# A change to a kernel

A Trainium2 kernel in Tile. Each change is traced through the code before it is run; then its result is given, and at the end why.

## The inputs

From the reference program:

~~~python
D_MODEL = 2048
BATCH = 1
SEQ = 512
DEPTH = 1
D_HGRN = D_MODEL // 2
HGRN_HEAD_DIM = 128
HGRN_HEADS = D_HGRN // HGRN_HEAD_DIM
D_POOL = D_MODEL - D_HGRN
POOL_WINDOWS = (2, 4, 8, 16)
POOL_GROUPS = len(POOL_WINDOWS)
POOL_GROUP_DIM = D_POOL // POOL_GROUPS
D_MIX = D_HGRN + D_POOL
D_IN = 4 * D_HGRN + D_POOL
D_FF = ((8 * D_MODEL // 3 + 255) // 256) * 256
CONV_WIDTH = 3
CHUNK = 64
N_MOD = 6
EPS = 1e-6
kernel_name = 'hymba_style_hgrn2_pool_hybrid'
_drawn_inputs = setup_inputs
def setup_inputs(seed: int = 0):
    key = jax.random.key(seed)
    ks = jax.random.split(key, 17)
    f32 = jnp.float32
    def nrm(k, shape, scale):
        return jax.random.normal(k, shape, f32) * scale
    def gain(k, shape):
        return 1.0 + 0.02 * jax.random.normal(k, shape, f32)
    return {
        'x': nrm(ks[0], (BATCH, SEQ, D_MODEL), 1.0),
        'c': nrm(ks[1], (BATCH, D_MODEL), 1.0),
        'ada_w': nrm(ks[2], (DEPTH, D_MODEL, N_MOD * D_MODEL), 0.5 * D_MODEL ** -0.5),
        'ada_b': nrm(ks[3], (DEPTH, N_MOD * D_MODEL), 0.01),
        'mix_norm_g': gain(ks[4], (DEPTH, D_MODEL)),
        'w_in': nrm(ks[5], (DEPTH, D_MODEL, D_IN), D_MODEL ** -0.5),
        'hgrn_lower_bounds': nrm(ks[6], (DEPTH, D_HGRN), 0.1),
        'hgrn_norm_g': gain(ks[7], (DEPTH, HGRN_HEAD_DIM)),
        'pool_w': nrm(ks[8], (DEPTH, POOL_GROUPS, POOL_GROUP_DIM, POOL_GROUP_DIM), POOL_GROUP_DIM ** -0.5),
        'pool_scale': gain(ks[9], (DEPTH, D_POOL)),
        'w_out': nrm(ks[10], (DEPTH, D_MIX, D_MODEL), D_MIX ** -0.5),
        'ffn_norm_g': gain(ks[11], (DEPTH, D_MODEL)),
        'w_up': nrm(ks[12], (DEPTH, D_MODEL, 2 * D_FF), D_MODEL ** -0.5),
        'conv_w': nrm(ks[13], (DEPTH, CONV_WIDTH, D_FF), CONV_WIDTH ** -0.5),
        'conv_b': nrm(ks[14], (DEPTH, D_FF), 0.01),
        'w_down': nrm(ks[15], (DEPTH, D_FF, D_MODEL), D_FF ** -0.5),
        'final_norm_g': gain(ks[16], (D_MODEL,)),
    }
def setup_inputs(seed=0):
    import zlib
    import numpy as np
    out = dict(_drawn_inputs(seed))
    spreads = {}
    factors = {'ada_b': 4.686,
     'mix_norm_g': 8.0,
     'hgrn_norm_g': 28.116,
     'pool_scale': 24.282,
     'ffn_norm_g': 23.299,
     'conv_b': 64.0,
     'final_norm_g': 8.374}
    for name, (base, spread) in spreads.items():
        noise = np.random.default_rng([zlib.crc32(name.encode()), seed]).standard_normal(out[name].shape)
        drawn = base * np.exp(spread * noise) if base else spread * noise
        out[name] = jnp.asarray(drawn.astype(out[name].dtype))
    for name, factor in factors.items():
        out[name] = (out[name] * factor).astype(out[name].dtype)
    return out
~~~

## The kernel

This version passes the check below. Parts that the changes do not touch are left out, as marked.

~~~python
from contextlib import ExitStack
from functools import partial
import concourse.bass as bass
import concourse.tile as tile
from concourse import mybir
from concourse._compat import with_exitstack
F32 = mybir.dt.float32
F32R = mybir.dt.float32r
U8 = mybir.dt.uint8
AF = mybir.ActivationFunctionType
ALU = mybir.AluOpType
P = 128
T = 512
KT = 16
NH = 8
NCH = T // P
NJ = 44
NP0 = 3
SD = (7, 7, 6)
JD = (4,)
NSP = sum(SD)
NDS = 16 * sum(JD[:-1]) // 8
EPS = 1e-6
LEVELS = (1, 2, 4, 8, 16, 32, 64)
MASKED = (1, 2, 4, 8, 16)
U = 1024
BORD = list(range(16))
PLU = ((16, 16), (19, 19), (16, 16), (16, 48), (16, 16), (13, 13), (16, 16))
C_G1, C_AB, C_G2, C_FG = 0, 16, 112, 128
C_LB, C_NG, C_PS, C_CW, C_CB = 144, 152, 153, 161, 293
C_ID, C_IC, C_N = 337, 465, 481
@with_exitstack
def trunk_kernel(ctx: ExitStack, tc: tile.TileContext, x, c, ada, w_in, w_qft, pool_w, w_out, w_up, w_ds, w_dn, cst, msk, out):
    nc = tc.nc
    V, A, G, E = nc.vector, nc.scalar, nc.gpsimd, nc.tensor
    cp = ctx.enter_context(tc.tile_pool(name="cp", bufs=1))
    sp = ctx.enter_context(tc.tile_pool(name="sp", bufs=1))
    tp = ctx.enter_context(tc.tile_pool(name="tp", bufs=73))
    rp = ctx.enter_context(tc.tile_pool(name="rp", bufs=9))
    wp = ctx.enter_context(tc.tile_pool(name="wp", bufs=3))
    dp = ctx.enter_context(tc.tile_pool(name="dp", bufs=2, space=bass.MemoryType.DRAM))
    pm = ctx.enter_context(tc.tile_pool(name="pm", bufs=4, space=bass.MemoryType.PSUM))
    ph = ctx.enter_context(tc.tile_pool(name="ph", bufs=4, space=bass.MemoryType.PSUM))
    def tt(dt=F32, n=T):
        return tp.tile([P, T], dt, tag="t", name="t")[:, :n]
    def th():
        return sp.tile([P, 256], F32, tag="th", bufs=6, name="th")
    def mm_ps():
        return pm.tile([P, T], F32, tag="mm", name="mm")
    def sm_ps():
        return ph.tile([P, T], F32, tag="sm", name="sm")
    cs = cp.tile([P, C_N], F32, name="cs")
    mk = cp.tile([P, len(MASKED) * 256], U8, name="mk")
    ident = cs[:, C_ID:C_ID + P]
    eps = cp.tile([P, 1], F32, name="eps")
    V.memset(eps, EPS)
    ones_m = cp.tile([P, P], F32, name="ones_m")
    V.memset(ones_m, 1.0 / (P * KT))
    ones_h = cp.tile([P, P], F32, name="ones_h")
    V.memset(ones_h, 1.0 / (P * P))
    ca = [rp.tile([P, U], F32, tag="raw", name="ca") for _ in range(2)]
    for i in range(2):
        nc.sync.dma_start(ca[i], c[:, i * U:(i + 1) * U].partition_broadcast(P))
    for i in range(2):
        A.activation(ca[i], ca[i], AF.Silu)
    lbt = cp.tile([P, NH], F32, name="lbt")
    oml = cp.tile([P, NH], F32, name="oml")
    lp = cp.tile([P, NH], F32, name="lp")
    lr = cp.tile([P, NH], F32, name="lr")
    lraw = cs[:, C_LB:C_LB + NH]
    def exp_ln_table():
        tc.keep_in_program_order(A.preload_act_table_set("natural_log_exp_and_others"))
    exp_ln_table()
    mods = [cp.tile([P, KT], F32, name=f"mod{i}") for i in range(6)]
    def gemv_load(src):
        rs = [rp.tile([P, U], F32, tag="raw", name="raw") for _ in range(2)]
        for i, r in enumerate(rs):
            nc.sync.dma_start(r, src[:, i * U:(i + 1) * U])
        return rs
    def gemv(src, vec, rs=None):
        a = sp.tile([P, 2], F32, tag="acc", bufs=4, name="acc")
        for i, r in enumerate(rs or gemv_load(src)):
            V.scalar_tensor_tensor(out=r, in0=r, scalar=1.0, in1=vec[i], op0=ALU.mult, op1=ALU.mult,
                                   accum_out=a[:, i:i + 1])
        return a
    def ada_tile(m, k, rows=None):
        a = gemv(ada[m * KT + k], ca, rows and rows.pop(k))
        if (m, k) == (1, 0):
            nc.sync.dma_start(cs, cst)
        b = cs[:, C_AB + m * KT + k:C_AB + m * KT + k + 1]
        V.scalar_tensor_tensor(out=mods[m][:, k:k + 1], in0=a[:, 0:1], scalar=a[:, 1:2], in1=b,
                               op0=ALU.add, op1=ALU.add)
    def split_weights(r, n, place=(0, 0)):
        w = wp.tile([P, 2 * U + P], F32R, tag="w", name="w")
        a, b = place
        b += 64 * (b < a)
        h, l = w[:, a:a + n], w[:, U + b:U + b + n]
        A.copy(h, r)
        V.tensor_tensor(l, r, h.bitcast(F32), op=ALU.subtract)
        return h, l
    class Stream:
        def __init__(self, aps, ahead, prep):
            self.aps, self.ahead, self.prep = aps, ahead, prep
            self.raw, self.hl, self.nr, self.np, self.i = {}, {}, 0, 0, -1
        def load(self, upto):
            while self.nr < len(self.aps) and self.nr <= upto:
                r = rp.tile([P, U], F32, tag="raw", name="raw")
                nc.sync.dma_start(r, self.aps[self.nr])
                self.raw[self.nr] = r
                self.nr += 1
        def get(self):
            self.i += 1
            n = (self.i + self.prep) // 2
            self.load(n + self.ahead)
            while self.np < len(self.aps) and self.np <= n:
                self.hl[self.np] = split_weights(self.raw.pop(self.np), U)
                self.np += 1
            u, half = divmod(self.i, 2)
            h, l = self.hl[u] if half == 0 else self.hl.pop(u)
            sl = slice(half * T, (half + 1) * T)
            return h[:, sl], l[:, sl]
    def mm3(o, wH, wL, mH, mL, start, stop):
        E.matmul(o, wH, mH, start=start, stop=False)
        E.matmul(o, wH, mL, start=False, stop=False)
        E.matmul(o, wL, mH, start=False, stop=stop)
    def rstd_of(ps, n=T):
        r = tt(n=n)
        A.activation(r, ps, AF.Ln, bias=eps)
        A.activation(r, r, AF.Exp, scale=-0.5)
        return r
    def hl_tiles():
        return (tp.tile([P, T], F32R, tag="t", name="hh"), tp.tile([P, T], F32R, tag="t", name="hl"))
    def split_scaled(src, sc):
        h, l = hl_tiles()
        A.activation(h, src, AF.Copy, scale=sc)
        V.scalar_tensor_tensor(out=l, in0=src, scalar=sc, in1=h.bitcast(F32), op0=ALU.mult, op1=ALU.subtract)
        return h, l
    def split_shifted(src, sh):
        h, l = hl_tiles()
        A.activation(h, src, AF.Identity, bias=sh)
        V.scalar_tensor_tensor(out=l, in0=src, scalar=sh, in1=h.bitcast(F32), op0=ALU.add, op1=ALU.subtract)
        return h, l
    def split(src, pool=False):
        h, l = hl_tiles()
        A.copy(h, src)
        (G if pool else V).tensor_tensor(l, src, h.bitcast(F32), op=ALU.subtract)
        return h, l
    def sumsq(ssa, k, t, eng):
        if k == 0:
            A.activation(ssa, t, AF.Square)
        else:
            s = tt(n=t.shape[-1])
            A.activation(s, t, AF.Square)
            eng.tensor_tensor(ssa, ssa, s, op=ALU.add)
    units = [w_in[i] for i in range(80)] + [w_out[2 * f + i] for i in range(2) for f in range(KT)]
    units += [w_up[j, q] for j in range(NP0) for q in range(4)]
    st = Stream(units, ahead=0, prep=2)
    accs = [mm_ps() for _ in range(4)] + [sm_ps() for _ in range(4)]
    xs, hs = [], []
    ssa = tt()
    a1 = cp.tile([P, KT], F32, name="a1")
    for k in range(KT):
        ada_tile(1, k)
        xt = tt()
        nc.sync.dma_start(xt, x[k])
        V.scalar_tensor_tensor(out=a1[:, k:k + 1], in0=mods[1][:, k:k + 1], scalar=1.0, in1=cs[:, C_G1 + k:C_G1 + k + 1],
                               op0=ALU.add, op1=ALU.mult)
        sumsq(ssa, k, xt, V)
        xs.append(xt)
        hs.append(split_scaled(xt, a1[:, k:k + 1]))
        for f in range(8):
            if f % 4 == 0:
                wH, wL = st.get()
            sl = slice((f % 4) * P, (f % 4 + 1) * P)
            mm3(accs[f], wH[:, sl], wL[:, sl], hs[k][0], hs[k][1], k == 0, k == KT - 1)
    st.ahead, st.prep = 1, 3
    mf = tt(n=len(MASKED) * 64)
    nc.sync.dma_start(mf, msk)
    for i in range(len(MASKED)):
        G.tensor_copy(mk[:, i * 256:(i + 1) * 256].rearrange("p (n c) -> p n c", n=NCH),
                      mf[:, i * 64:(i + 1) * 64].unsqueeze(1).broadcast_to([P, NCH, 64]))
    V.tensor_tensor(lp, lraw, lraw, op=ALU.subtract)
    A.activation(lp, lp, AF.Exp)
    V.reciprocal(lr, lp)
    V.tensor_tensor(lp, lp, lr, op=ALU.mult)
    V.tensor_tensor(lbt, lp, lp, op=ALU.subtract)
    V.tensor_scalar(lbt, lbt, 0.0, 1.0, ALU.max, ALU.min)
# ... lines 188 to 205 left out
    biases = cp.tile([P, KT + 2 * NP0], F32, name="biases")
    ngs = cp.tile([P, 1], F32, name="ngs")
    V.tensor_scalar(ngs, cs[:, C_NG:C_NG + 1], float(P) ** -0.5, None, ALU.mult)
    def log_sig(z):
        a = tt()
        A.activation(a, z, AF.Abs)
        A.activation(a, a, AF.Exp, scale=-1.0)
        A.activation(a, a, AF.Ln, bias=1.0)
        V.scalar_tensor_tensor(out=a, in0=z, scalar=0.0, in1=a, op0=ALU.min, op1=ALU.subtract)
        return a
    def silu_batch(items):
        for z, b in items:
            tc.keep_in_program_order(A.activation(z, z, AF.Silu, bias=b))
        exp_ln_table()
    def bias_col(f):
        b = BORD.index(f)
        return biases[:, b:b + 1]
    def biased(f):
        z = raw_z.pop(f)
        if f < KT:
            V.tensor_scalar(z, z, bias_col(f), None, ALU.add)
        return z
    def zi(hd, f):
        return 2 * hd + f + (hd >= 4) * 8
    def have(hd, f):
        i = zi(hd, f)
        return nbias[0] > BORD.index(i) if i < KT else i in raw_z
    def fin_q(hd):
        if hd % 2 == 0:
            items = []
            for i in range(2):
                f = zi(hd + i, 0)
                qs[hd + i] = raw_z.pop(f)
                items.append((qs[hd + i], bias_col(f) if f < KT else 0.0))
            silu_batch(items)
        A.activation(qs[hd], qs[hd], AF.Copy, scale=oml[:, hd:hd + 1])
    def fin_f(hd):
        z = biased(zi(hd, 1))
        m = log_sig(z)
        r = tt()
        V.tensor_tensor(r, m, z, op=ALU.subtract)
        kk = tt()
        A.activation(kk, r, AF.Exp)
        A.activation(z, z, AF.Exp, scale=-1.0)
        A.activation(z, z, AF.Ln, scale=lbt[:, hd:hd + 1], bias=1.0)
        V.tensor_tensor(m, m, z, op=ALU.add)
        ks[hd], lfs[hd], rs[hd] = kk, m, r
    def chunks(t):
        return t.rearrange("p (n t) -> p n t", n=NCH)
    def hgrn(hd):
# ... lines 256 to 263 left out
        X = {}
        sls = [slice(n * P, (n + 1) * P) for n in range(NCH)]
        def vw(t, h):
            return t.rearrange("p (b u h) -> p b u h", u=2, h=h)
        def cw(t, h):
            return t[:, :256].rearrange("p (b h) -> p b h", h=h)
        def diag_pe():
            X["d"] = d = sm_ps()
            for sl in sls:
                E.matmul(d[:, sl], kk[:, sl], q[:, sl], start=True, stop=True)
        def diag_cp():
            X["sc"] = sc = tt()
            V.tensor_tensor(chunks(sc), chunks(X.pop("d")), ident.unsqueeze(1).broadcast_to([P, NCH, P]), op=ALU.mult)
# ... lines 277 to 280 left out
            def ends(u):
                return cv[:, :, u, h - 1:h].broadcast_to([P, nb, h])
# ... lines 283 to 307 left out
        def lev_cp(li):
            h = LEVELS[li]
            s, sc = X.pop(("s", li)), X["sc"]
            if h in MASKED:
                V.copy_predicated(vw(sc, h)[:, :, 1, :], cw(mk[:, li * 256:(li + 1) * 256], h), cw(s, h))
            else:
                w = 2 * h
                for b in range(P // w):
                    src = s[b * w:b * w + h, :256].rearrange("p (n b h) -> p n b h", n=NCH, h=h)[:, :, b, :]
                    A.copy(chunks(sc[b * w:b * w + h])[:, :, b * w + h:b * w + w], src)
        def fin_vec():
            ce = chunks(c_)
            X["el"] = el = sp.tile([P, NCH], F32, tag="el", bufs=4, name="el")
            A.activation(el, ce[:, :, P - 1], AF.Exp)
            X["kd"] = r_
            A.activation(r_, r_, AF.Exp)
            A.activation(c_, c_, AF.Exp)
            V.tensor_tensor(q, q, c_, op=ALU.mult)
        def kt_pe():
            kd = X.pop("kd")
            X["kp"] = kp = sm_ps()
            for n in range(NCH - 1):
                E.transpose(kp[:, sls[n]], kd[:, sls[n]], ident)
        def kt_cp():
            X["kT"] = kT = tt()
            A.copy(kT[:, :3 * P], X.pop("kp")[:, :3 * P])
        def s_pe():
            kT, v = X.pop("kT"), vs[hd // 4]
            X["dS"] = dS = sm_ps()
            for n in range(NCH - 1):
                E.matmul(dS[:, sls[n]], kT[:, sls[n]], v[n][:, f0:f0 + P], start=True, stop=True)
        def s_cp():
            dS, el = X.pop("dS"), X.pop("el")
            X["S"] = S = tt()
            A.copy(S[:, sls[0]], dS[:, sls[0]])
            for n in range(1, NCH - 1):
                V.scalar_tensor_tensor(out=S[:, sls[n]], in0=S[:, sls[n - 1]], scalar=el[:, n:n + 1], in1=dS[:, sls[n]],
                                       op0=ALU.mult, op1=ALU.add)
        def o_pe():
            S, sc, v = X.pop("S"), X.pop("sc"), vs[hd // 4]
            X["o"] = o = sm_ps()
            for n in range(NCH):
                E.matmul(o[:, sls[n]], v[n][:, f0:f0 + P], sc[:, sls[n]], start=True, stop=n == 0)
                if n:
                    E.matmul(o[:, sls[n]], S[:, sls[n - 1]], q[:, sls[n]], start=False, stop=True)
        def o_cp():
            o = X.pop("o")
            X["sq"] = sq = tt()
            A.activation(sq, o, AF.Square)
            X["y"] = y = tt()
            A.activation(y, o, AF.Copy, scale=ngs)
        def n_pe():
            X["n"] = nrm = sm_ps()
            E.matmul(nrm, ones_h, X.pop("sq"), start=True, stop=True)
        def n_cp():
            y = X.pop("y")
            V.tensor_tensor(y, y, rstd_of(X.pop("n")), op=ALU.mult)
            ys[hd] = y
        def nop():
            pass
# ... lines 368 to 383 left out
    def fin_u(ui):
# ... lines 385 to 397 left out
        hd_ = sp.tile([P, 16], F32, tag="uh", bufs=2, name="uh")
        V.tensor_tensor(hd_[:, :w - 1], p[:, :w - 1], cs[:, C_IC:C_IC + w - 1], op=ALU.mult)
        V.scalar_tensor_tensor(out=p, in0=p, scalar=1.0 / w, in1=b, op0=ALU.mult, op1=ALU.subtract)
# ... lines 401 to 403 left out
        V.tensor_tensor(l, p, h.bitcast(F32), op=ALU.subtract)
        pooled[ui] = (h, l)
        yield
    POOLW = (2, 4, 8, 16)
    def pool_all():
        for gi in range(4):
# ... lines 410 to 413 left out
            r = rp.tile([P, U], F32, tag="raw", name="raw")
# ... lines 415 to 436 left out
    def pump(n=1):
        for _ in range(n):
            i = 0
            while i < len(bg):
                r = next(bg[i], None)
                if r is None:
                    bg.pop(i)
                elif r:
                    i += 1
                else:
                    break
    pq = []
    def pump_pool():
        while pq:
            try:
                next(pq[0])
                break
            except StopIteration:
                pq.pop(0)
    def bcast_vec(m):
        ps = sm_ps()
        E.transpose(ps[:KT, :P], m, ident)
        row = sp.tile([KT, P], F32, tag="row", bufs=2, name="row")
        A.copy(row, ps[:KT, :P])
        d = dp.tile([KT, P], F32, tag="dv", name="dv")
# ... lines 462 to 464 left out
        for i in range(2):
            r = rp.tile([P, U], F32, tag="raw", name="sb")
# ... lines 467 to 469 left out
    def bias_all():
        sb = bcast_vec(mods[0])
        yield
        for f in range(KT):
            a = gemv(w_qft[f], sb)
            V.tensor_tensor(biases[:, f:f + 1], a[:, 0:1], a[:, 1:2], op=ALU.add)
            nbias[0] += 1
            yield
    def std_tile(srcs, o, side=None):
        n = len(srcs)
        for k in range(n):
            if k % 4 == 0:
                wH, wL = st.get()
            sl = slice((k % 4) * P, (k % 4 + 1) * P)
            mm3(o, wH[:, sl], wL[:, sl], srcs[k][0], srcs[k][1], k == 0, k == n - 1)
            if side is not None and k % 4 == 3:
                side()
    adaq = [(0, k) for k in range(KT)]
    def mk_side(pumps=0.0, adas=0.0, bgs=0.0, pools=0.0):
        acc = [0.0, 0.0, 0.0, 0.0]
        def f():
            for i, (r, fn) in enumerate(((pumps, pump), (adas, ada_next), (bgs, lambda: next(bgen, None)), (pools, pump_pool))):
                acc[i] += r
                while acc[i] >= 1:
                    acc[i] -= 1
                    fn()
        return f
    def ada_next():
        if adaq:
            ada_tile(*adaq.pop(0))
    def x_scale():
        for k in range(KT):
            V.scalar_tensor_tensor(out=xs[k], in0=xs[k], scalar=a1[:, k:k + 1], in1=rb0, op0=ALU.mult, op1=ALU.mult)
            yield
# ... lines 504 to 506 left out
    def resplit1():
        for k in range(len(hs_new), len(hs_new) + 4):
            hs_new.append(split_shifted(xs[k], mods[0][:, k:k + 1]))
# ... lines 510 to 516 left out
        V.tensor_tensor(z, o, rb0, op=ALU.mult)
# ... lines 518 to 523 left out
    def proj_i(g, side):
# ... lines 525 to 535 left out
        for n in range(NCH):
            t = tt()
            A.copy(t, o[n])
            vs[g].append(t)
    bg += [hgrn(hd) for hd in range(4)]
    proj_i(0, mk_side(pumps=0.5, bgs=0.4))
    pq += [pool_all()]
    sd = mk_side(pumps=0.75, adas=0.25, bgs=0.32, pools=0.5)
    for f in range(8, 16):
        o = mm_ps()
        std_tile(hs, o, side=sd)
        z = tt()
        A.copy(z, o)
        raw_z[f + 8] = z
        if f % 2:
            bg.append(hgrn(f // 2))
    proj_i(1, mk_side(pumps=0.75, adas=0.5, pools=0.5))
    for _ in bgen:
# ... lines 554 to 556 left out
    for hd in range(8):
        o = mm_ps()
        std_tile(hs, o, side=sd)
        t = tt()
        A.copy(t, o)
        gs.append(t)
    while pq:
        pump_pool()
    x1 = []
    hs = [split(ys.pop(k)) for k in range(NH, 2 * NH)]
    sd = mk_side(pumps=1, adas=0.5)
    def gate_silu():
        silu_batch([(t, 0.0) for t in gs])
    def gate_y():
        for hd in range(8):
            if hd in ys and gs[hd] is not None:
                V.tensor_tensor(ys[hd], ys[hd], gs[hd], op=ALU.mult)
                gs[hd] = None
    for f in range(KT):
        xr = tt()
        nc.sync.dma_start(xr, x[f])
        o = mm_ps()
        std_tile(hs, o, side=sd)
        V.scalar_tensor_tensor(out=xr, in0=o, scalar=mods[2][:, f:f + 1], in1=xr, op0=ALU.mult, op1=ALU.add)
        x1.append(xr)
        if f == 3:
            gate_silu()
        if f > 3:
            gate_y()
    while bg:
        pump()
        gate_y()
    hs = [split(ys.pop(k)) for k in range(NH)]
    while len(adaq) > KT:
        ada_next()
    a2 = cp.tile([P, KT], F32, name="a2")
    V.scalar_tensor_tensor(out=a2, in0=mods[4], scalar=1.0, in1=cs[:, C_G2:C_G2 + KT], op0=ALU.add, op1=ALU.mult)
    h2 = []
    def scaled(k):
        h2.append(split_scaled(x1[k], a2[:, k:k + 1]))
    sd = mk_side(adas=0.2)
    ssa = tt()
    for f in range(KT):
        o = mm_ps()
        std_tile(hs, o, side=sd)
        V.scalar_tensor_tensor(out=x1[f], in0=o, scalar=mods[2][:, f:f + 1], in1=x1[f], op0=ALU.mult, op1=ALU.add)
        sumsq(ssa, f, x1[f], V)
        if f < 8:
            scaled(f)
    for k in range(8, KT):
        scaled(k)
    def up_mm(hs, mid=None, post=None):
        oa, ov = mm_ps(), mm_ps()
        for kh in range(2):
            for o in (oa, ov):
                for k in (8 * kh, 8 * kh + 4):
                    wH, wL = st.get()
                    for i in range(4):
                        sl = slice(i * P, (i + 1) * P)
                        mm3(o, wH[:, sl], wL[:, sl], *hs[k + i], k + i == 0, k + i == KT - 1)
                    if post is not None:
                        post()
                if o is oa and kh == 0 and mid is not None:
                    mid()
        return oa, ov
    def glu(j, a, v):
        t = tt()
        w0, w1, w2 = (cs[:, C_CW + i * NJ + j:C_CW + i * NJ + j + 1] for i in range(3))
        A.activation(t, a, AF.Identity, scale=w2, bias=cs[:, C_CB + j:C_CB + j + 1])
        V.scalar_tensor_tensor(out=t[:, 1:], in0=a[:, :T - 1], scalar=w1, in1=t[:, 1:], op0=ALU.mult, op1=ALU.add)
        V.scalar_tensor_tensor(out=t[:, 2:], in0=a[:, :T - 2], scalar=w0, in1=t[:, 2:], op0=ALU.mult, op1=ALU.add)
        A.activation(t, t, AF.Silu)
        V.tensor_tensor(t, t, v, op=ALU.mult)
        return t
    P1, Q5, P2, P7, Q3, P6, Q4 = SEQ = range(7)
    BANK = {Q5: "W", Q3: "W", P1: "X", P2: "X", P7: "Z", Q4: "Z", P6: "Y"}
    class Fast:
        def __init__(self, groups):
            self.groups = groups
            self.events = {}
            self.hl, self.raw = {}, {}
            self.at = -100
            for n in range(len(groups)):
                s = 7 * n
                self.put(s - 7, partial(self.load, n, "T", 1))
                self.put(s - 7, partial(self.load, n, P1, 0))
                self.put(s - 4, partial(self.load, n, P2, 2))
                self.put(s - 3, partial(self.first, n))
                self.put(s - 2, partial(self.load, n, Q3, 3))
                self.put(s + 3, partial(self.split, n, P6, "T", False))
                self.put(s + 3, partial(self.fourth, n))
                self.put(s - 1, partial(self.split, n, Q5, "T", False))
                self.put(s - 1, partial(self.dsum, n, "T", 3))
                for i in (P1, P2, P7, Q3):
                    self.put(s + i - 2, partial(self.split, n, i, i, i != P2))
                self.put(s + 4, partial(self.split, n, Q4, "T", True))
        def put(self, step, fn):
            self.events.setdefault(step, []).append(fn)
        def load(self, n, key, q):
            r = self.new(n)
            nc.sync.dma_start(r, self.groups[n][q])
            self.raw[n, key] = r
        def new(self, n):
            return rp.tile([P, U], F32, tag="raw", name="raw")[:, :self.groups[n][0].shape[-1]]
        def first(self, n):
            r = self.new(n)
            V.tensor_tensor(r, self.raw[n, P1], self.raw[n, "T"], op=ALU.add)
            self.raw[n, P7] = self.raw[n, "T"]
            self.raw[n, "T"] = r
            self.dsum(n, P7, 3)
        def dsum(self, n, key, q):
            G.dma_start(self.raw[n, key], self.groups[n][q], accum_op=ALU.add)
        def fourth(self, n):
            t = self.raw[n, "T"]
            V.tensor_tensor(t, t, self.raw.pop((n, P2)), op=ALU.add)
        def split(self, n, i, key, drop):
            self.hl[n, i] = split_weights(self.raw[n, key], self.groups[n][0].shape[-1], PLU[i])
            if drop:
                del self.raw[n, key]
        def upto(self, step):
            for s in range(self.at + 1, step + 1):
                for fn in self.events.pop(s, ()):
                    fn()
            self.at = max(self.at, step)
    groups, off = [[w_up[j, q] for q in range(4)] for j in range(NP0, NJ)], 0
    for m in SD:
        for _ in range(8):
            groups.append([])
            for _ in range(4):
                groups[-1].append(w_ds[off:off + P * m * P].rearrange("(p n) -> p n", p=P))
                off += P * m * P
    fast = Fast(groups)
    nstep = [0]
    def product(n, i, opnd, banks):
        fast.upto(nstep[0])
        nstep[0] += 1
        wH, wL = fast.hl.pop((n, i))
        o = banks[BANK[i]][:, :256]
        first = i in (Q5, P1, P7, P6)
        for k in range(len(opnd)):
            sl = slice(k * P, (k + 1) * P)
            mH, mL = opnd[k]
            E.matmul(o, wH[:, sl], mH, start=first and k == 0, stop=False, skip_group_check=True)
            E.matmul(o, wH[:, sl], mL, start=False, stop=False, skip_group_check=True)
            E.matmul(o, wL[:, sl], mH, start=False, stop=k == len(opnd) - 1, skip_group_check=True)
    def new_banks():
        return {"X": mm_ps(), "Z": mm_ps(), "Y": sm_ps(), "W": sm_ps()}
    def split2(src):
        h, l = split(src)
        return [(h[:, i * 256:(i + 1) * 256], l[:, i * 256:(i + 1) * 256]) for i in range(2)]
    rb2, raws = [], []
    x1d = dp.tile([KT, P, T], F32, tag="x1d", name="x1d", bufs=1)
    def mid():
        ps = sm_ps()
        E.matmul(ps, ones_m, ssa, start=True, stop=True)
        rb2.append(rstd_of(ps))
    for f in range(KT):
        nc.sync.dma_start(x1d[f], x1[f])
    hop = {i: [] for i in range(7)}
    A1, A2 = [], []
    def make_a():
        for k in range(KT):
            V.scalar_tensor_tensor(out=x1[k], in0=x1[k], scalar=a2[:, k:k + 1], in1=rb2[0], op0=ALU.mult, op1=ALU.mult)
            if k % 2 == 0:
                A1.append(tt())
                A2.append(tt())
            c = slice((k % 2) * 256, (k % 2 + 1) * 256)
            A.activation(A1[-1][:, c], x1[k][:, :256], AF.Identity, bias=mods[3][:, k:k + 1])
            A.activation(A2[-1][:, c], x1[k][:, 256:], AF.Identity, bias=mods[3][:, k:k + 1])
            if k % 4 == 3:
                yield
        x1.clear()
    def make_h():
        for m in range(4):
            hop[P1] += split2(A1[m])
        yield
        S1 = []
        for m in range(4):
            t = tt()
            V.tensor_tensor(t, A2[m], A2[m + 4], op=ALU.subtract)
            S1.append(t)
            hop[Q5] += split2(t)
        yield
        for m in range(4):
            hop[P2] += split2(A1[m + 4])
        yield
        for m in range(4):
            V.tensor_tensor(A2[m], A1[m], A2[m], op=ALU.subtract)
            hop[P7] += split2(A2[m])
        yield
        for m in range(4):
            V.tensor_tensor(S1[m], A1[m], S1[m], op=ALU.subtract)
            V.tensor_tensor(A1[m + 4], A1[m + 4], S1[m], op=ALU.subtract)
            hop[Q3] += split2(A1[m + 4])
        yield
        for m in range(4):
            hop[P6] += split2(S1[m])
        yield
        for m in range(4):
            hop[Q4] += split2(A2[m + 4])
    ma, mh = make_a(), make_h()
    vec2 = []
    bload = {}
    def bias_load(i):
        if i < 2 * NP0:
            bload[i] = gemv_load(w_qft[KT + i])
    def bias2(i):
        a = gemv(None, vec2[0], bload.pop(i))
        V.tensor_tensor(biases[:, KT + i:KT + i + 1], a[:, 0:1], a[:, 1:2], op=ALU.add)
        if i == 2 * NP0 - 1:
            vec2.clear()
    ad = dp.tile([NJ - 2 * NSP, P, T], F32, tag="ad", name="ad", bufs=1)
    od = dp.tile([7, NSP, P, 256], F32, tag="od", name="od", bufs=1)
    OIX = {P2: 0, Q4: 1, Q5: 2, P7: 3, Q3: 4, P6: 5, P1: 6}
    held = {}
    def emit(j, t):
        if j >= 2 * NSP:
            nc.sync.dma_start(ad[j - 2 * NSP], t)
            return
        held[j] = t
        if j ^ 1 not in held:
            return
        p = j // 2
        a, b = held.pop(2 * p), held.pop(2 * p + 1)
        s, r = tt(), tt()
        lo, hi = slice(0, 256), slice(256, 512)
        V.tensor_tensor(s[:, lo], a[:, hi], b[:, hi], op=ALU.subtract)
        V.tensor_tensor(s[:, hi], a[:, lo], a[:, hi], op=ALU.subtract)
        V.tensor_tensor(r[:, hi], a[:, lo], s[:, lo], op=ALU.subtract)
        V.tensor_tensor(r[:, lo], b[:, lo], r[:, hi], op=ALU.subtract)
        for i, q in ((0, b), (2, s), (4, r)):
            nc.sync.dma_start(od[i:i + 2, p].rearrange("i p t -> p i t"), q.rearrange("p (i t) -> p i t", i=2))
        nc.sync.dma_start(od[6, p], a[:, lo])
    def late(jj):
        for i in (2 * jj, 2 * jj + 1):
            V.tensor_scalar(raws[i], raws[i], biases[:, KT + i:KT + i + 1], None, ALU.add)
        emit(jj, glu(jj, raws[2 * jj], raws[2 * jj + 1]))
        raws[2 * jj] = raws[2 * jj + 1] = None
    sides = [None, [lambda: next(ma, None)] * 4 + [partial(bias_load, 0), partial(bias2, 0), partial(bias_load, 1), partial(bias2, 1)],
             [partial(bias_load, 2), partial(bias2, 2), partial(bias_load, 3), partial(bias2, 3)]]
    def side2():
        q = sides[jj]
        if q:
            q.pop(0)()
        elif jj == NP0 - 1:
            next(mh, None)
    for jj in range(NP0):
        pr = up_mm(h2, mid if jj == 0 else None, side2 if jj else None)
        for o in pr:
            z = tt()
            V.tensor_tensor(z, o, rb2[0], op=ALU.mult)
            raws.append(z)
        if jj == 0:
            while adaq:
                ada_next()
            vec2.append(bcast_vec(mods[3]))
        if jj == NP0 - 2:
            fast.upto(-5)
    h2.clear()
    todo = {(1, P7): partial(late, 0), (2, P1): partial(bias_load, 4), (2, Q4): partial(bias2, 4), (3, P7): partial(late, 1),
            (4, P1): partial(bias_load, 5), (4, Q4): partial(bias2, 5), (5, P7): partial(late, 2)}
    arow = {}
    def ada_load(k):
        arow[k] = gemv_load(ada[5 * KT + k])
    for k in range(KT):
        todo[7 + 2 * k, P1] = partial(ada_load, k)
        todo[7 + 2 * k, Q4] = partial(ada_tile, 5, k, arow)
    def group(n, opnds, ready=None, done=None):
        b = new_banks()
        a, v = tt(), tt()
        u, e = th(), th()
        for i in SEQ:
            if ready is not None:
                ready(i)
            product(n, i, opnds[i], b)
            X, Y, Z, W = (b[k][:, :256] for k in "XYZW")
            if i == P1:
                A.copy(u, X)
            elif i == Q5:
                A.copy(e, W)
            elif i == P2:
                A.copy(a[:, :256], X)
            elif i == P7:
                V.tensor_tensor(e, e, Z, op=ALU.subtract)
            elif i == P6:
                V.tensor_tensor(u, u, Y, op=ALU.subtract)
                V.tensor_tensor(v[:, 256:], e, u, op=ALU.subtract)
                V.tensor_tensor(v[:, :256], W, u, op=ALU.subtract)
            elif i == Q4:
                V.tensor_tensor(a[:, 256:], Z, u, op=ALU.add)
            if done is not None:
                done(i)
            if (n, i) in todo:
                todo.pop((n, i))()
        return a, v
    def hop_ready(i):
        while len(hop[i]) < 8:
            next(mh, None)
    seq = [(f, k) for ci, n in enumerate(JD) for f in range(KT) for k in range(n)]
    class Down:
        def __init__(self):
            self.raw, self.hl, self.nl, self.ns, self.at = {}, {}, 0, 0, 0
        def load(self, upto):
            while self.nl < min(upto, w_dn.shape[0]):
                r = rp.tile([P, U], F32, tag="raw", name="raw")
                nc.sync.dma_start(r, w_dn[self.nl])
                self.raw[self.nl] = r
                self.nl += 1
        def split(self, upto):
            while self.ns < min(upto, NDS):
                self.hl[self.ns] = split_weights(self.raw.pop(self.ns), U)
                self.ns += 1
        def get(self):
            u, c = divmod(self.at, 8)
            if c == 0:
                self.load(u + 6)
                self.split(u + 3)
                self.hl.pop(u - 1, None)
            self.at += 1
            wH, wL = self.hl[u]
            return wH[:, c * P:(c + 1) * P], wL[:, c * P:(c + 1) * P]
    dn = Down()
    dact = []
    def act_pair(p):
        r = rp.tile([P, U], F32, tag="raw", name="raw")
        nc.sync.dma_start(r.rearrange("p (i t) -> p i t", i=2), ad[2 * p:2 * p + 2].rearrange("i p t -> p i t"))
        for i in range(2):
            dact.append(split(r[:, i * T:(i + 1) * T]))
    npair = [0]
    def act_more(upto):
        while npair[0] < upto:
            act_pair(npair[0])
            npair[0] += 1
    dop = []
    def operands(c, i):
        p0, m = sum(SD[:c]), SD[c]
        res = []
        for q in range(0, m, 4):
            w = min(4, m - q)
            r = rp.tile([P, U], F32, tag="raw", name="raw")
            nc.sync.dma_start(r[:, :w * 256].rearrange("p (m t) -> p m t", m=w),
                              od[OIX[i], p0 + q:p0 + q + w].rearrange("m p t -> p m t"))
            for g in range(0, w, 2):
                src = r[:, g * 256:(g + min(2, w - g)) * 256]
                if w - g > 1:
                    res += split2(src)
                else:
                    t = tp.tile([P, T], F32R, tag="t", name="hh")
                    h, l = t[:, :256], t[:, 256:]
                    A.copy(h, src)
                    V.tensor_tensor(l, src, h.bitcast(F32), op=ALU.subtract)
                    res.append((h, l))
        return res
    def handover(c, old):
        def f(i):
            old[i] = None
            if c < len(SD):
                dop[c][i] = operands(c, i)
            else:
                act_more(min(JD[0] // 2, i))
                if i >= P6:
                    if NDS:
                        dn.load(2 * (i - P6) + 2)
                        dn.split(i - P6 + 1)
                    else:
                        ws_next()
        return f
    for m in SD:
        dop.append({})
    x1 += [None] * KT
    def x1_load(f):
        if f < KT:
            x1[f] = tt()
            nc.sync.dma_start(x1[f], x1d[f])
    ws = []
    def ws_next():
        u = NDS + len(ws) // 2
        if u < w_dn.shape[0]:
            dn.load(u + 4)
            r = dn.raw.pop(u)
            ws.extend(split(r[:, i * T:(i + 1) * T]) for i in range(2))
    pend = None
    for n in range(NJ - NP0):
        r = (n + NP0,) + group(n, hop, hop_ready if n == 0 else None, handover(0, hop) if n == NJ - NP0 - 1 else None)
        if pend is not None:
            emit(pend[0], glu(*pend))
        pend = r
    emit(pend[0], glu(*pend))
    ng = NJ - NP0
    for c in range(len(SD)):
        for f in range(8):
            if c == 0:
                x1_load(f)
                x1_load(f + 8)
            a, v = group(ng, dop[c], None, handover(c + 1, dop[c]) if f == 7 else None)
            ng += 1
            for i, q in ((f + 8, v), (f, a)):
                V.scalar_tensor_tensor(out=x1[i], in0=q, scalar=mods[5][:, i:i + 1], in1=x1[i], op0=ALU.mult, op1=ALU.add)
    act_more(JD[0] // 2)
    for ci, n in enumerate(JD[:-1]):
        nxt = sum(JD[:ci + 2]) // 2
        for f in range(KT):
            o = mm_ps() if f % 2 else sm_ps()
            for k in range(n):
                wH, wL = dn.get()
                mm3(o, wH, wL, *dact[k], k == 0, k == n - 1)
            if f >= 4 and f % 2 == 0:
                act_more(min(nxt, npair[0] + 1))
            if ci == len(JD) - 2 and f >= 6 and f % 2 == 0:
                ws_next()
            V.scalar_tensor_tensor(out=x1[f], in0=o, scalar=mods[5][:, f:f + 1], in1=x1[f], op0=ALU.mult, op1=ALU.add)
        act_more(nxt)
        del dact[:n]
    exp_ln_table()
    ssa = tt()
    HT = T // 2
    n = JD[-1]
    for hf in range(2):
        c0 = slice(hf * HT, (hf + 1) * HT)
        xf = [x1[f][:, c0] for f in range(KT)]
        sl2 = []
        for f in range(KT):
            if f % 2 == 0:
                ws_next()
            wH, wL = ws[f]
            o = (mm_ps() if f % 2 else sm_ps())[:, :HT]
            for k in range(n):
                sl = slice(k * P, (k + 1) * P)
                mm3(o, wH[:, sl], wL[:, sl], dact[k][0][:, c0], dact[k][1][:, c0], k == 0, k == n - 1)
            V.scalar_tensor_tensor(out=xf[f], in0=o, scalar=mods[5][:, f:f + 1], in1=xf[f], op0=ALU.mult, op1=ALU.add)
            if f < KT - 2:
                sumsq(ssa[:, c0], f, xf[f], V)
            else:
                sl2.append(tt(n=HT))
                A.activation(sl2[-1], xf[f], AF.Square)
        for f in range(KT):
            A.activation(xf[f], xf[f], AF.Copy, scale=cs[:, C_FG + f:C_FG + f + 1])
        ps = sm_ps()[:, :HT]
        E.matmul(ps, ones_m, ssa[:, c0], start=True, stop=False)
        E.matmul(ps, ones_m, sl2[0], start=False, stop=False)
        E.matmul(ps, ones_m, sl2[1], start=False, stop=True)
        rb = rstd_of(ps, HT)
        for g in range(4):
            ob = rp.tile([P, U], F32, tag="raw", name="ob")
            for i in range(4):
                f = 4 * g + i
                (G if i == 2 else V).tensor_tensor(ob[:, i * HT:(i + 1) * HT], xf[f], rb, op=ALU.mult)
            nc.sync.dma_start(out[4 * g:4 * g + 4, :, c0].rearrange("f p t -> p f t"),
                              ob.rearrange("p (f t) -> p f t", f=4))
def _layout(inputs):
    import numpy as np
    def ac(a):
        return np.ascontiguousarray(a)
    def cols(v):
        return v.reshape(-1, P).T
    x = ac(inputs["x"][0].T).reshape(KT, P, T)
    ada = ac(inputs["ada_w"][0].T).reshape(96, P, KT * P)
    def std(w):
        k, f = w.shape
        w = w.reshape(2, k // 2 // P, P, f // P, P).transpose(3, 0, 2, 1, 4)
        return ac(w).reshape(2 * (f // P), P, U)
# ... lines 1018 to 1025 left out
    qfu = np.concatenate([qf[:, :4].reshape(2048, 8, P), u.reshape(2048, 8, P)], axis=1)[:, BORD]
    up0 = np.stack([inputs["w_up"][0][:, (h * NJ + j) * P:(h * NJ + j + 1) * P] for j in range(NP0) for h in range(2)], axis=1)
    w_qft = ac(np.concatenate([qfu, up0], axis=1).transpose(1, 2, 0))
    pool_w = ac(inputs["pool_w"][0].reshape(4, 2, P, 256).transpose(0, 2, 1, 3)).reshape(4, P, 512)
    wo = inputs["w_out"][0]
    w_out = std(np.concatenate([wo[1024:], wo[:1024]], axis=0))
    w_up = ac(inputs["w_up"][0].reshape(2, 8, P, 2, NJ, P).transpose(4, 0, 3, 2, 1, 5)).reshape(NJ, 4, P, U)
    wd = inputs["w_down"][0].reshape(NJ, P, KT, P)
    w_ds, p0 = [], 0
    for m in SD:
        w = wd[2 * p0:2 * (p0 + m)].reshape(m, 2, P, 2, 8, P).transpose(4, 1, 3, 2, 0, 5)
        w_ds.append(ac(w).reshape(-1))
        p0 += m
    w_ds = np.concatenate(w_ds)
    wd = wd[2 * NSP:]
    w_dn = np.concatenate([wd[sum(JD[:i]):sum(JD[:i + 1])].transpose(2, 0, 1, 3).reshape(-1, P, P) for i in range(len(JD))])
    w_dn = ac(w_dn.reshape(-1, 8, P, P).transpose(0, 2, 1, 3)).reshape(-1, P, U)
    cw = inputs["conv_w"][0]
    t = np.arange(16)
# ... lines 1045 to 1048 left out
        np.eye(P, dtype=np.float32), np.broadcast_to((1.0 / (t + 1)).astype(np.float32), (P, 16)),
# ... lines 1050 to 1052 left out
    for h in MASKED:
        j = np.arange(64)[None, :]
        tpos = (j // h) * 2 * h + h + j % h
        ms.append(((s // (2 * h) == tpos // (2 * h)) & (s % (2 * h) < h)).astype(np.float32))
    msk = np.concatenate(ms, axis=1)
    return [x, ac(inputs["c"]), ada, ac(w_in), w_qft, pool_w, w_out, w_up, w_ds, w_dn, ac(cst), ac(msk)]
def kernel(**inputs):
    import numpy as _np
# ... lines 1061 to 1066 left out
    for i, a in enumerate(_layout({k: _np.asarray(v) for k, v in inputs.items()})):
        arrays[f"in_{i}_dram"] = a
        args.append(nc.dram_tensor(f"in_{i}_dram", a.shape, _mybir.dt.from_np(a.dtype), kind="ExternalInput").ap())
    args.append(nc.dram_tensor("out_0_dram", (KT, P, T), F32, kind="ExternalOutput").ap())
# ... lines 1071 to 1076 left out
~~~

## The check

Each version is built for the chip and then run in the instruction-level simulator with its race detector on. The run must end, and the outputs must be finite and agree with the reference within bounds. A version can fail by a data race, a semaphore race, a deadlock, NaN or inf, wrong values, a read of memory that it has not written, or a refusal by the build. The simulator fills memory that was never written with NaN and refuses most reads of bytes that still belong to an earlier tile. Tile gives a tile its slot at its first write; tiles of one tag take their slots in the order in which the code first writes them, while other ready work may be reordered; a deadlock over slots is found when the kernel is built.

## Change 1, to the kernel above

~~~diff
--- before.py
+++ after.py
@@ -16,8 +16,9 @@
 NCH = T // P
 NJ = 44
 NP0 = 3
-SD = (7, 7, 6)
-JD = (4,)
+SD = (6, 6, 6)
+MID = (3, 3, 2)
+JD = (4, 4)
 NSP = sum(SD)
 NDS = 16 * sum(JD[:-1]) // 8
 EPS = 1e-6
@@ -83,8 +84,8 @@
             V.scalar_tensor_tensor(out=r, in0=r, scalar=1.0, in1=vec[i], op0=ALU.mult, op1=ALU.mult,
                                    accum_out=a[:, i:i + 1])
         return a
-    def ada_tile(m, k, rows=None):
-        a = gemv(ada[m * KT + k], ca, rows and rows.pop(k))
+    def ada_tile(m, k):
+        a = gemv(ada[m * KT + k], ca)
         if (m, k) == (1, 0):
             nc.sync.dma_start(cs, cst)
         b = cs[:, C_AB + m * KT + k:C_AB + m * KT + k + 1]
@@ -631,13 +632,21 @@
     P1, Q5, P2, P7, Q3, P6, Q4 = SEQ = range(7)
     BANK = {Q5: "W", Q3: "W", P1: "X", P2: "X", P7: "Z", Q4: "Z", P6: "Y"}
     class Fast:
-        def __init__(self, groups):
+        def __init__(self, groups, extra):
             self.groups = groups
             self.events = {}
             self.hl, self.raw = {}, {}
             self.at = -100
+            self.start = []
+            u = 0
             for n in range(len(groups)):
-                s = 7 * n
+                for _ in range(extra.get(n, 0)):
+                    s = 7 * n + u
+                    self.put(s - 4, partial(self.load_plain, u))
+                    self.put(s - 2, partial(self.split_plain, u))
+                    u += 1
+                s = 7 * n + u
+                self.start.append(s)
                 self.put(s - 7, partial(self.load, n, "T", 1))
                 self.put(s - 7, partial(self.load, n, P1, 0))
                 self.put(s - 4, partial(self.load, n, P2, 2))
@@ -656,6 +665,12 @@
             r = self.new(n)
             nc.sync.dma_start(r, self.groups[n][q])
             self.raw[n, key] = r
+        def load_plain(self, u):
+            r = rp.tile([P, U], F32, tag="raw", name="raw")
+            nc.sync.dma_start(r, w_dn[u])
+            self.raw["p", u] = r
+        def split_plain(self, u):
+            self.hl["p", u] = split_weights(self.raw.pop(("p", u)), U)
         def new(self, n):
             return rp.tile([P, U], F32, tag="raw", name="raw")[:, :self.groups[n][0].shape[-1]]
         def first(self, n):
@@ -685,7 +700,8 @@
             for _ in range(4):
                 groups[-1].append(w_ds[off:off + P * m * P].rearrange("(p n) -> p n", p=P))
                 off += P * m * P
-    fast = Fast(groups)
+    NU = NJ - NP0
+    fast = Fast(groups, {NU + 8 * c: m for c, m in enumerate(MID)})
     nstep = [0]
     def product(n, i, opnd, banks):
         fast.upto(nstep[0])
@@ -816,11 +832,22 @@
     todo = {(1, P7): partial(late, 0), (2, P1): partial(bias_load, 4), (2, Q4): partial(bias2, 4), (3, P7): partial(late, 1),
             (4, P1): partial(bias_load, 5), (4, Q4): partial(bias2, 5), (5, P7): partial(late, 2)}
     arow = {}
-    def ada_load(k):
-        arow[k] = gemv_load(ada[5 * KT + k])
-    for k in range(KT):
-        todo[7 + 2 * k, P1] = partial(ada_load, k)
-        todo[7 + 2 * k, Q4] = partial(ada_tile, 5, k, arow)
+    def ada_load(i):
+        arow[i] = r = rp.tile([P, U], F32, tag="raw", name="raw")
+        nc.sync.dma_start(r, ada[5 * KT + i // 2][:, i % 2 * U:(i % 2 + 1) * U])
+    def ada_half(i):
+        if i % 2 == 0:
+            arow["a"] = sp.tile([P, 2], F32, tag="acc", bufs=4, name="acc")
+        a, r, k = arow["a"], arow.pop(i), i // 2
+        V.scalar_tensor_tensor(out=r, in0=r, scalar=1.0, in1=ca[i % 2], op0=ALU.mult, op1=ALU.mult,
+                               accum_out=a[:, i % 2:i % 2 + 1])
+        if i % 2:
+            b = cs[:, C_AB + 5 * KT + k:C_AB + 5 * KT + k + 1]
+            V.scalar_tensor_tensor(out=mods[5][:, k:k + 1], in0=a[:, 0:1], scalar=a[:, 1:2], in1=b,
+                                   op0=ALU.add, op1=ALU.add)
+    for i in range(2 * KT):
+        todo[7 + i, P2] = partial(ada_load, i)
+        todo[7 + i, P6] = partial(ada_half, i)
     def group(n, opnds, ready=None, done=None):
         b = new_banks()
         a, v = tt(), tt()
@@ -876,6 +903,7 @@
             wH, wL = self.hl[u]
             return wH[:, c * P:(c + 1) * P], wL[:, c * P:(c + 1) * P]
     dn = Down()
+    dn.nl = NDS
     dact = []
     def act_pair(p):
         r = rp.tile([P, U], F32, tag="raw", name="raw")
@@ -888,38 +916,34 @@
             act_pair(npair[0])
             npair[0] += 1
     dop = []
-    def operands(c, i):
+    oraw = {}
+    def oload(c, i):
         p0, m = sum(SD[:c]), SD[c]
-        res = []
+        oraw[c, i] = []
         for q in range(0, m, 4):
             w = min(4, m - q)
             r = rp.tile([P, U], F32, tag="raw", name="raw")
             nc.sync.dma_start(r[:, :w * 256].rearrange("p (m t) -> p m t", m=w),
                               od[OIX[i], p0 + q:p0 + q + w].rearrange("m p t -> p m t"))
+            oraw[c, i].append((r, w))
+    def osplit(c, i):
+        dop[c][i] = []
+        for r, w in oraw.pop((c, i)):
             for g in range(0, w, 2):
-                src = r[:, g * 256:(g + min(2, w - g)) * 256]
-                if w - g > 1:
-                    res += split2(src)
-                else:
-                    t = tp.tile([P, T], F32R, tag="t", name="hh")
-                    h, l = t[:, :256], t[:, 256:]
-                    A.copy(h, src)
-                    V.tensor_tensor(l, src, h.bitcast(F32), op=ALU.subtract)
-                    res.append((h, l))
-        return res
-    def handover(c, old):
+                dop[c][i] += split2(r[:, g * 256:(g + 2) * 256])
+    for c, m in enumerate(MID):
+        F = fast.start[NU + 8 * c]
+        M = F - m
+        for i, t in zip(SEQ, (M - 4, M - 2, M, M + 1, M + 2, F + 1, F + 3)):
+            fast.put(t - 3, partial(oload, c, i))
+            fast.put(t, partial(osplit, c, i))
+    def release(old, c):
         def f(i):
             old[i] = None
-            if c < len(SD):
-                dop[c][i] = operands(c, i)
-            else:
-                act_more(min(JD[0] // 2, i))
+            if c == len(SD):
+                act_more(JD[0] // 2 + min(JD[1] // 2, i))
                 if i >= P6:
-                    if NDS:
-                        dn.load(2 * (i - P6) + 2)
-                        dn.split(i - P6 + 1)
-                    else:
-                        ws_next()
+                    ws_next()
         return f
     for m in SD:
         dop.append({})
@@ -936,37 +960,42 @@
             r = dn.raw.pop(u)
             ws.extend(split(r[:, i * T:(i + 1) * T]) for i in range(2))
     pend = None
-    for n in range(NJ - NP0):
-        r = (n + NP0,) + group(n, hop, hop_ready if n == 0 else None, handover(0, hop) if n == NJ - NP0 - 1 else None)
+    for n in range(NU):
+        r = (n + NP0,) + group(n, hop, hop_ready if n == 0 else None, release(hop, 0) if n == NU - 1 else None)
         if pend is not None:
             emit(pend[0], glu(*pend))
         pend = r
     emit(pend[0], glu(*pend))
-    ng = NJ - NP0
+    act_more(JD[0] // 2)
+    ng, up = NU, 0
+    def middle(u):
+        fast.upto(nstep[0])
+        nstep[0] += 1
+        wH, wL = fast.hl.pop(("p", u))
+        for f in (2 * u, 2 * u + 1):
+            if x1[f] is None:
+                x1_load(f)
+            o = mm_ps() if f % 2 else sm_ps()
+            for k in range(JD[0]):
+                sl = slice((f % 2 * JD[0] + k) * P, (f % 2 * JD[0] + k + 1) * P)
+                mm3(o, wH[:, sl], wL[:, sl], *dact[k], k == 0, k == JD[0] - 1)
+            V.scalar_tensor_tensor(out=x1[f], in0=o, scalar=mods[5][:, f:f + 1], in1=x1[f], op0=ALU.mult, op1=ALU.add)
     for c in range(len(SD)):
+        if c == 0:
+            for f in range(2 * MID[0]):
+                x1_load(f)
+        for _ in range(MID[c]):
+            middle(up)
+            up += 1
         for f in range(8):
-            if c == 0:
-                x1_load(f)
-                x1_load(f + 8)
-            a, v = group(ng, dop[c], None, handover(c + 1, dop[c]) if f == 7 else None)
+            for i in (f, f + 8):
+                if x1[i] is None:
+                    x1_load(i)
+            a, v = group(ng, dop[c], None, release(dop[c], c + 1) if f == 7 else None)
             ng += 1
             for i, q in ((f + 8, v), (f, a)):
                 V.scalar_tensor_tensor(out=x1[i], in0=q, scalar=mods[5][:, i:i + 1], in1=x1[i], op0=ALU.mult, op1=ALU.add)
-    act_more(JD[0] // 2)
-    for ci, n in enumerate(JD[:-1]):
-        nxt = sum(JD[:ci + 2]) // 2
-        for f in range(KT):
-            o = mm_ps() if f % 2 else sm_ps()
-            for k in range(n):
-                wH, wL = dn.get()
-                mm3(o, wH, wL, *dact[k], k == 0, k == n - 1)
-            if f >= 4 and f % 2 == 0:
-                act_more(min(nxt, npair[0] + 1))
-            if ci == len(JD) - 2 and f >= 6 and f % 2 == 0:
-                ws_next()
-            V.scalar_tensor_tensor(out=x1[f], in0=o, scalar=mods[5][:, f:f + 1], in1=x1[f], op0=ALU.mult, op1=ALU.add)
-        act_more(nxt)
-        del dact[:n]
+    del dact[:JD[0]]
     exp_ln_table()
     ssa = tt()
     HT = T // 2
~~~

### Trace

1. The diff in order:
   - Constants: SD=(6,6,6), MID=(3,3,2), JD=(4,4), so NSP=18 and NDS=8.
   - `ada_tile` loses `rows`.
   - `Fast` takes `extra`, shifts group starts by plain units and records `start`. `load_plain` uses a "raw" slot and `split_plain` a "w" slot.
   - `ada_load`/`ada_half` go one half row at a time, at P2 and P6 of groups 7 to 38.
   - `dn.nl = NDS`.
   - `operands` becomes `oload` ("raw") and `osplit` ("t"), placed as `Fast` events three steps apart.
   - `handover` becomes `release`.
   - `act_more(JD[0] // 2)` now stands after the last `emit`. `middle` does the first JD part between groups, in banks of tags "mm" and "sm", and adds into `x1`. The old JD loop goes.

2. Shapes. `ad` has 44-36=8 tiles and JD sums to 8. `w_dn` has 128 blocks, 16 units. In `_layout`, unit u holds f=2u, 2u+1 with k=0..3, and `middle` slices `(f % 2 * JD[0] + k) * P`, the same index. MID sums to 8=NDS units. `dn.nl = NDS` makes `ws_next` start at unit 8. These agree.

3. Does every `osplit` piece have width 512? With m=6, q=0 gives w=4 and q=4 gives w=2, so g steps over full pairs and `split2` gets 512 columns. Three splits give six halves, matching the 6*128=768 weight columns. Each `oload` takes two raw tiles.

4. Step numbers. NU=41. Group 40 starts at 7*40=280 and takes steps 280 to 286. For n=41 the extras sit at s=287, 288, 289, so F=`start[41]`=290 and M=287. `product` and `middle` each advance `nstep` once, so step and event agree. Each step t splits the weights of step t+2: `split_plain` at s-2, group splits at s+i-2. That keeps three "w" tiles, which is `bufs=3`.

5. Is `od` written before `oload` reads it? The last pair, j=35, comes from n=32 and is emitted after group 33. The first `oload` for c=0 is at 280. The DRAM tile is written earlier in the program, so that read is covered.

6. `ada_half`: for i=0 the `acc` tile is created, column 0 is written at (7,P6) and column 1 at (8,P6), and `mods[5][:, 0:1]` follows. For i=31 this lands at n=38. `mods[5]` is complete before `middle(0)`. The two `ca` tiles have their last reads at n=37 and n=38 and leave the raw tag, so nine raw slots are open at group 40.

7. Slots of tag "t" in the middle phase: operands 7*6=42, `x1` 16, `dact` 8, and a, v with successors about 4, about 70 of 73. During a change of c, old operands leave before or as new ones come, since `osplit` 0 runs at step 283, after products 0 to 2 are done. No excess in count appears here.

8. Do nine raw slots suffice around group 40? `oload` times are t-3 for t=(283,285,287,288,289,291,293): 280, 282, 284, 285, 286, 288, 290. Group 41 loads T and P1 at 283, P2 at 286, and `first` is at 287. Plain loads are at 283, 284, 285 and splits at 285, 286, 287. Live raw tiles after each step:
   - 279: P2, P7, T, Q3 of group 40 = 4.
   - 280: +o0 (2) = 6.
   - 281: P7 dropped = 5.
   - 282: Q3 dropped, +o1 (2) = 6.
   - 283: P2 popped, +p0, +T', +P1', o0 split = 6.
   - 284: T dropped, +p1, +o2 (2) = 8.
   - 285: p0 split, +p2, o1 split, +o3 (2) = 8.
   - 286: p1 split, +P2', +o4 (2) = 10.

   Ten exceeds nine, but an excess in program order alone need not hang, since later ready work may move ahead. The release of p2 has to be tested.

9. p2 is freed by `split_plain(2)` at step 287. Its "w" slot needs product 286 finished, and that product reads only `hop[Q4]` and weights already split. So p2 can go early, and the second tile of o4 gets its slot. The nine slots then hold T', P1', P2', o2 (2), o3 (2), o4 (2).

10. What comes next in the raw tag's order? After group 40 the code runs the two `emit` calls and then `act_more(JD[0] // 2)`, before `middle` calls `fast.upto(287)`. `act_pair(0)` is `r = rp.tile(... tag="raw" ...)` followed by its DMA, the next raw first write. Can any of the nine be freed without it?
    - o2: freed by `osplit(0, P2)` at 287. Its `hh`/`hl` tiles have tag "t". Tiles of one tag are first written in code order, and the "t" tiles of `dact.append(split(...))` come earlier. Those read the `act_pair` raw tile, so `osplit` cannot pass it.
    - o3, o4: split at 288 and 289, behind the same "t" tiles.
    - T', P1': both are read by `V.tensor_tensor(r, self.raw[n, P1], self.raw[n, "T"], ...)` in `first`. Its output `r` is a raw tile later in the raw order than both `act_pair` tiles.
    - P2': its last reader is `fourth` at F+3=293, which adds into that new T. It is stuck behind the same tile.

    So none is freed: `act_pair(0)` needs a slot, and every holder waits directly or through tag order for `act_pair(0)`.

11. Recheck of the count against the earlier kernel: there `operands` loaded and split on the spot, so no operand raw tile stayed live over `act_more`. The three-step lead is new, and six operand tiles plus three weight tiles fill `bufs=9` exactly. Unused slots from `ca` are already counted. The earlier `x1_load` tiles and `glu` tiles use tag "t", not "raw", and free nothing here.

12. Remaining places. PSUM in `middle` alternates `mm_ps` and `sm_ps`, each group starting with `k == 0` in its own bank. `x1` is loaded before each add by the `is None` tests. The last `release` runs `act_more(2 + min(2, i))`, reaching four pairs, and after `del dact[:JD[0]]` the final four remain in k order. No wrong value shows there.

13. Weighing: arithmetic, layout and DRAM order hold as far as printed. The one fault is the slot cycle at step 286, fixed by the tag orders rather than by timing. The forecast is a deadlock over the raw slots found at the build, before any value is computed.

Verdict before the run: it deadlocks (chance of passing: 7 in 100).

### Result

The version deadlocked.

~~~text
DeadlockException: Deadlock detected!
Tile hl_7051 (needed by I-7053, InstTensorTensor from kernel.py::147) is waiting for a slot of tag 't' of pool 'tp' (bufs=73); all of that tag's slots are held by hh_6683, hh_6687, hh_6691, hh_6695, hh_6713, hh_6719, hh_6725, hh_6731, hh_6747, hh_6751, hh_6755, hh_6759, hh_6776, hh_6781, hh_6786, hh_6791, hh_6942, hh_6948, hh_6954, hh_6960, hh_6994, hh_6998, hh_7002, hh_7006, hh_7042, hh_7046, hh_7050, hl_6684, hl_6688, hl_6692, hl_6696, hl_6714, hl_6720, hl_6726, hl_6732, hl_6748, hl_6752, hl_6756, hl_6760, hl_6777, hl_6782, hl_6787, hl_6792, hl_6943, hl_6949, hl_6955, hl_6961, hl_6995, hl_69 [cut]
Tile w_7391 (needed by I-7392, InstTensorCopy from kernel.py::99) is waiting for a slot of tag 'w' (without tag= or offset=, a tile's tag is its name) of pool 'wp' (bufs=3); all of that tag's slots are held by w_6964, w_7222, w_7363.
Tile mm_7320 (needed by I-7425, InstMatmult from kernel.py::715) is waiting for a slot of tag 'mm' (without tag= or offset=, a tile's tag is its name) of pool 'pm' (bufs=4); all of that tag's slots are held by mm_6800, mm_7087, mm_7088, mm_7319.
Tile raw_7359 (needed by I-7361, InstDMACopy from kernel.py::79) is waiting for a slot of tag 'raw' (without tag= or offset=, a tile's tag is its name) of pool 'rp' (bufs=9); all of that tag's slots are held by ca_86, ca_87, raw_7187, raw_7225, raw_7252, raw_7330, raw_7332, sb_6387, sb_6389.
If the tiles on a line above must be live at the same time, raise bufs= for their tag or give some of them another tag.
  line 1100, in kernel: with _tile.TileContext(nc) as tc:
~~~

## Trying a fix

The message stops in group 0: `hl_7051` is the third `hop[Q4]` split; the `t` holder list is cut. `make_a` reaches `x1.clear()` only at a fifth `next`, but `sides[1]` calls four. So `x1` keeps sixteen tiles before `x1 += [None] * KT`. The change's `if x1[i] is None` therefore skips the reloads of 6 to 15: the later adds keep ten old tiles live and would use wrong data. With 53 `hop` tiles, 63 of 73 slots are gone. The other tags' lines follow from that stall. Resetting `x1` restores the reloads; dropping the tests would load tiles twice. The cycle of steps 8 to 10 also stands, over `act_pair(0)`: loading it before group 40 needs only `ad[0:4]`, written after group 37.

~~~diff
--- before.py
+++ after.py
@@ -948,5 +948,5 @@
     for m in SD:
         dop.append({})
-    x1 += [None] * KT
+    x1[:] = [None] * KT
     def x1_load(f):
         if f < KT:
@@ -962,4 +962,6 @@
     pend = None
     for n in range(NU):
+        if n == NU - 1:
+            act_more(JD[0] // 2)
         r = (n + NP0,) + group(n, hop, hop_ready if n == 0 else None, release(hop, 0) if n == NU - 1 else None)
         if pend is not None:
@@ -967,5 +969,4 @@
         pend = r
     emit(pend[0], glu(*pend))
-    act_more(JD[0] // 2)
     ng, up = NU, 0
     def middle(u):
~~~

Old `x1` tiles now end at `make_a`, and each one is reloaded before its add. Before group 40 four raw tiles are live, so the two activation pairs fit; `t` then reaches about 69 of 73. Later raw counts touch ten in program order, but `osplit` can release operand tiles without a later raw tile. The remaining risk is tight ordering over raw slots at the three changes of `c`, with `t` near 70. A pass is likely. Chance of passing: 80 in 100.

The patched version passed the check.

The run confirms that the two edits together pass: the build orders all instructions and the values agree; the patched version was not run on a chip. The reset cures the stale list; the moved `act_more` acts only from group 40 on and cannot explain the stall in group 0. No run tested the moved `act_more` alone, so the need for it rests on the recount. It gives up eight `t` slots through group 40. The 53 `hop` tiles and the ten `x1` tiles are counted from the code, since the message's holder list is cut. The unreached `x1.clear()` could still be mended.

## Why change 1 failed

A tile keeps its slot until its last access in the program, not until the list that holds it is meant to be cleared. The rule comes from the code and the message. A generator's lines after its last `yield` run only at one more `next`, and `make_a` does not get it.

What protected these lines before the change was the unconditional `x1_load(f)` and `x1_load(f + 8)`: they replaced each of the 16 entries before its own first add, so the stale entries had no late access. `x1[:] = [None] * KT` is a cure, because the `is None` tests then reload each entry before its add, so the old tiles have no late access; the stale tiles also held scaled values instead of the `x1d` residual.

The second rule is for the raw tag: a tile cannot get a slot when every holder's release waits, through a read or through a tag's order, for that tile's own first write. By the recount `act_pair(0)` stood in that place; before the change `operands` loaded and split at once, so no operand tile stayed in the raw tag over that call.

On a chip. The build stops while the instructions are being ordered, so no program exists and nothing reaches a chip.

The trace in hindsight. The outcome was right, but the cause was not the one that the message reports. Step 13 chose the raw cycle at step 286; the message shows tag `t` full near group 0. Step 12 is false: "`x1` is loaded before each add by the `is None` tests". Only entries 0 to 5 are loaded again; ten are stale. Its "No wrong value shows there" is false too, since the adds for those ten would go onto scaled tiles. Step 13 is false: "The one fault"; the stale list is another, and for the same reason its claim that the arithmetic holds is false. The counts of steps 8 and 9 recount correctly, and so does the cycle of step 10, but no run shows whether that cycle alone would stop the build: the patched version removes both at once. No deciding step rested on left-out lines.

To carry over. When a change replaces an unconditional reload with a test on what a list holds, check what the list really holds when the test runs. Where a generator is meant to clear it, count the `next` calls that must reach the clearing line; a stale entry extends its tile's slot up to the new late access.
